# A change to a kernel

A Trainium2 kernel in raw Bass. Each change is traced through the code before it is run; then its result is given, and at the end why.

## The inputs

From the reference program:

~~~python
D_MODEL = 1024
BATCH = 1
SEQ = 1024
DEPTH = 1
CHUNK = 64
EPS = 1e-6
ROPE_THETA = 10000.0
GLA_HEADS = 4
GLA_DK = 64
GLA_DV = 128
GLA_GATE_RANK = 16
GLA_TAU = 16.0
DSA_HEADS = 4
DSA_HEAD_DIM = 128
IDX_HEADS = 4
IDX_DIM = 64
TOPK_MAX = 256
Q_BLOCK = 128
D_FF = 4 * D_MODEL
GLA_QK = GLA_HEADS * GLA_DK
GLA_V = GLA_HEADS * GLA_DV
DSA_Q = DSA_HEADS * DSA_HEAD_DIM
IDX_Q = IDX_HEADS * IDX_DIM
SPLITS = (GLA_QK, GLA_QK, GLA_V, GLA_GATE_RANK, GLA_V, DSA_Q, DSA_HEAD_DIM, DSA_HEAD_DIM, IDX_Q, IDX_DIM, IDX_HEADS)
D_IN = sum(SPLITS)
D_MIX = GLA_V + DSA_Q
kernel_name = 'hymba_gla_dsa_sandwich_block'
_drawn_inputs = setup_inputs
def setup_inputs(seed: int = 0) -> dict:
    key = jax.random.key(seed)
    ks = jax.random.split(key, 16)
    f32 = jnp.float32
    def gain(k, shape):
        return 1.0 + 0.02 * jax.random.normal(k, shape, f32)
    return {
        'x': jax.random.normal(ks[0], (BATCH, SEQ, D_MODEL), f32),
        'norm_mix_pre': gain(ks[1], (DEPTH, D_MODEL)),
        'w_in': jax.random.normal(ks[2], (DEPTH, D_MODEL, D_IN), f32) * D_MODEL ** -0.5,
        'gla_gate_w2': jax.random.normal(ks[3], (DEPTH, GLA_GATE_RANK, GLA_QK), f32) * GLA_GATE_RANK ** -0.5,
        'gla_gate_b': 0.1 * jax.random.normal(ks[4], (DEPTH, GLA_QK), f32),
        'gla_norm_w': gain(ks[5], (DEPTH, GLA_DV)),
        'idx_k_norm_w': gain(ks[6], (DEPTH, IDX_DIM)),
        'idx_k_norm_b': 0.02 * jax.random.normal(ks[7], (DEPTH, IDX_DIM), f32),
        'w_out': jax.random.normal(ks[8], (DEPTH, D_MIX, D_MODEL), f32) * D_MIX ** -0.5,
        'norm_mix_post': gain(ks[9], (DEPTH, D_MODEL)),
        'norm_ffn_pre': gain(ks[10], (DEPTH, D_MODEL)),
        'w_ff1': jax.random.normal(ks[11], (DEPTH, D_MODEL, D_FF), f32) * D_MODEL ** -0.5,
        'w_ff2': jax.random.normal(ks[12], (DEPTH, D_FF, D_MODEL), f32) * D_FF ** -0.5,
        'norm_ffn_post': gain(ks[13], (DEPTH, D_MODEL)),
    }
def setup_inputs(seed=0):
    import zlib
    import numpy as np
    out = dict(_drawn_inputs(seed))
    spreads = {}
    factors = {'gla_norm_w': 3.386,
     'idx_k_norm_w': 200.0,
     'idx_k_norm_b': 200.0,
     'norm_mix_post': 10.294,
     'norm_ffn_pre': 43.38,
     'norm_ffn_post': 54.207}
    for name, (base, spread) in spreads.items():
        noise = np.random.default_rng([zlib.crc32(name.encode()), seed]).standard_normal(out[name].shape)
        drawn = base * np.exp(spread * noise) if base else spread * noise
        out[name] = __import__('jax').numpy.asarray(drawn.astype(out[name].dtype))
    for name, factor in factors.items():
        out[name] = (out[name] * factor).astype(out[name].dtype)
    return out
~~~

## The kernel

This version passes the check below. Parts that the changes do not touch are left out, as marked.

~~~python
from contextlib import ExitStack
import numpy as np
import concourse.bass as bass
from concourse import mybir
F32 = mybir.dt.float32
F32R = mybir.dt.float32r
BF16 = mybir.dt.bfloat16
I32 = mybir.dt.int32
U8 = mybir.dt.uint8
I8 = mybir.dt.int8
ALU = mybir.AluOpType
ACT = mybir.ActivationFunctionType
AX = mybir.AxisListType
P = 128
S = 1024
D = 1024
ST = S // P
KT = D // P
HALF = 512
EPS = 1e-6
CHUNK = 64
GLA_HEADS, GLA_DK, GLA_DV, GATE_RANK, GLA_TAU = 4, 64, 128, 16, 16.0
DSA_HEADS, DSA_DIM = 4, 128
IDX_HEADS, IDX_DIM = 4, 64
TOPK = min(256, S // 4)
D_FF = 4 * D
ROPE_THETA = 10000.0
SPLITS = (256, 256, 512, 16, 512, 512, 128, 128, 256, 64, 4)
(OFF_GQ, OFF_GK, OFF_GV, OFF_GLR, OFF_GR, OFF_DQ, OFF_DK, OFF_DV, OFF_IQ, OFF_IK, OFF_IW) = (
    int(o) for o in np.cumsum((0,) + SPLITS[:-1]))
SMALL = 128 + IDX_DIM + IDX_HEADS
# ... lines 32 to 39 stand in the diff
GV_SLOTS = 3
GROUPS = D_FF // (4 * P)
def rope_rows(dim, heads_per_tile):
# ... lines 43 to 49 left out
def shape_constants():
    cos_d, sin_d, _, _ = rope_rows(DSA_DIM, 1)
    cos_i, sin_i, cos_k, sin_k = rope_rows(IDX_DIM, 2)
# ... lines 53 to 60 left out
def hybrid_block(nc, t_in, out):
    x_d = t_in["x"][0]
    w_in_d = t_in["w_in"][0].rearrange("(k p) n -> p k n", p=P)
# ... lines 64 to 72 left out
    with base:
        used = set()
        def sb_in(stack):
            def sb(name, shape, dtype=F32):
                assert name not in used
                used.add(name)
                return stack.enter_context(nc.sbuf_tensor(name, shape, dtype))
# ... lines 80 to 82 left out
        sb = sb_in(base)
        ps = base.enter_context(nc.psum_tensor("ps", [P, 8, HALF], F32))
# ... lines 85 to 89 left out
        half_neg = sb("half_neg", [P, 8])
        STAT_A, STAT_R, STAT_M, STAT_X, STAT_F = 0, 8, 16, 24, 32
        att = ExitStack()
        sb = sb_in(att)
        rope_mem = ExitStack()
        sb = sb_in(rope_mem)
# ... lines 96 to 101 left out
        sb = sb_in(att)
        ring_hi = sb("ring_hi", [P, RING_A, 1024], F32R)
        ring_lo = sb("ring_lo", [P, RING_A, 1024], F32R)
        scores = sb("scores", [P, 4608 + P])
# ... lines 106 to 124 left out
        sb = sb_in(gate_mem)
        cum = sb("cum", [P, 2, S])
        gate_mem.close()
        sb = sb_in(att)
        q_bd = sb("q_bd", [P, 2, 4, P])
        attn_m = sb("attn_m", [P, 2, 4, P])
# ... lines 131 to 137 stand in the diff
        idx = ExitStack()
        sb = sb_in(idx)
        iq = sb("iq", [P, 2, S])
# ... lines 141 to 144 left out
        ikw = sb("ikw", [P, ST, IDX_DIM + IDX_HEADS])
        iw = sb("iw", [P, ST, IDX_HEADS])
        ik_stat = sb("ik_stat", [P, 4, ST])
        ik_w = sb("ik_w_sb", [P, IDX_DIM])
        ik_b = sb("ik_b_sb", [P, IDX_DIM])
        idx2 = ExitStack()
        sb = sb_in(idx2)
        relu_s = sb("relu_s", [P, 4, HALF])
        idx2.close()
        sb = sb_in(idx)
# ... lines 155 to 159 left out
        glr = sb("glr", [GATE_RANK, S])
# ... lines 161 to 165 left out
        sb = sb_in(gla)
        q_dec = sb("q_dec", [P, 2, S])
        k_inv = sb("k_inv", [P, 2, S])
        k_end = sb("k_end", [P, 2, S])
        k_nat = sb("k_nat", [P, ST, 256])
        gv = sb("gv", [P, GV_SLOTS, HALF])
        gr = sb("gr", [P, 2, HALF])
# ... lines 173 to 182 left out
        sb = sb_in(dsa)
# ... lines 184 to 194 left out
        sb = sb_in(op)
# ... lines 196 to 206 left out
        sb = sb_in(ffn)
# ... lines 208 to 211 left out
        acc = sb("acc", [P, ST, D])
        h_act = sb("h_act", [P, 2, HALF])
        w_fpost = sb("w_fpost", [P, D])
        x1_in = sb("x1_in", [P, 2, D])
        sq_junk2 = sb("sq_junk2", [P, D], BF16)
        ffn.close()
        names = """consts_loaded small_loaded x_loaded0 x_loaded1 x_loaded2 raw_loaded0 raw_loaded1
            w_hi weights_split
# ... lines 220 to 226 stand in the diff
            rope_in0 rope_in1 rope_step roped logit_ready masked exp_done p_norm pt_ready pt_evac dsa_out
            out_ready out_evac x_res0 x_res1 x1_ready x1_out0 x1_out1 x1_norm
# ... lines 229 to 236 stand in the diff
            SO.append(SO[-1] + (b + 1) * P)
        SO[7] = SO[6] + S
        PIECES = [(b, c, min(HALF, (b + 1) * P - c)) for b in range(2, 8) for c in range(0, (b + 1) * P, HALF)]
        def ring(u):
            if u >= U_OUT + 4:
                return wx_hi[:, u - U_OUT - 4, :], wx_lo[:, u - U_OUT - 4, :]
            return ring_hi[:, u % RING_A, :], ring_lo[:, u % RING_A, :]
        def raw_landed(u):
            slot, total = u % 2, 0
            for v in range(slot, u + 1, 2):
                total += 32 if v in (U_SMALL, U_SMALL + 1) else 16
            return slot, total
        raw_sem = [q["raw_loaded0"], q["raw_loaded1"]]
        FFN_RAW_BASE = [raw_landed(U_FFN - 2)[1], raw_landed(U_FFN - 1)[1]]
        gv_sem = [q["gv_loaded0"], q["gv_loaded1"], q["gv_loaded2"]]
        gr_sem = [q["gr_loaded0"], q["gr_loaded1"]]
        silu_out = [q["silu_out0"], q["silu_out1"]]
# ... lines 254 to 259 stand in the diff
        LAST_PROJ_JOB, PROJ_BEFORE_GQ, jobs = {}, None, 0
        FIRST_PROJ_JOB = {}
        for step in STEPS:
            if step[0] == "iq":
                jobs += 4
                for u in (U_IQ, U_IQ + 1):
                    LAST_PROJ_JOB[u], FIRST_PROJ_JOB[u] = jobs, 0
# ... lines 267 to 273 stand in the diff
            elif step[0] in ("small", "gv", "gr"):
                if step == ("gr",):
                    GR_JOB = jobs
                jobs += ST
                first, units = {"small": (U_SMALL, 2), "gv": (U_GV, 4), "gr": (U_GR, 4)}[step[0]]
# ... lines 279 to 286 stand in the diff
            sp.dma_start(ident[:], t_in["ident"]).then_inc(q["consts_loaded"], 16)
            sp.dma_start(w_pre[:], t_in["norm_mix_pre"].to_broadcast([P, D])).then_inc(q["consts_loaded"], 16)
            for s in range(3):
                sp.dma_start(x_in[:, s, :], x_d[s * P:(s + 1) * P, :]).then_inc(x_sem[s], 16)
# ... lines 291 to 296 left out
            def load_unit(u):
# ... lines 298 to 300 left out
                if u in (U_SMALL, U_SMALL + 1):
                    k0 = 4 * (u - U_SMALL)
                    dst = raw[:, u % 2, 0:4 * SMALL].rearrange("p (k n) -> p k n", k=4)
# ... lines 304 to 317 stand in the diff
            load_unit(0)
            load_unit(1)
            for s in range(3, ST):
                sp.wait_ge(q["xn_ready"], s - 2)
                sp.dma_start(x_in[:, s % 3, :], x_d[s * P:(s + 1) * P, :]).then_inc(x_sem[s % 3], 16)
            load_unit(2)
            load_unit(3)
            sp.wait_ge(q["turn_ready"], 2 * ST)
            sp.dma_start(ik_w[:], t_in["idx_k_norm_w"].to_broadcast([P, IDX_DIM])).then_inc(q["tables_i"], 16)
            sp.dma_start(ik_b[:], t_in["idx_k_norm_b"].to_broadcast([P, IDX_DIM])).then_inc(q["tables_i"], 16)
# ... lines 328 to 332 left out
            for r in range(4):
                o = r ^ 1
                sp.dma_start(iq_sw[32 * r:32 * r + 32, :, :], iq[32 * o:32 * o + 32, :, :]).then_inc(q["iq_swapped"], 16)
# ... lines 336 to 350 left out
            for n in range(ST):
                if n >= GV_SLOTS:
                    sp.wait_ge(q["o_ready"], n - GV_SLOTS + 1)
                sp.dma_start(gv[:, n % GV_SLOTS, :], gv_raw[n * P:(n + 1) * P, :]).then_inc(gv_sem[n % GV_SLOTS], 16)
                if n >= 2:
                    sp.wait_ge(q["og_ready"], n - 1)
                sp.dma_start(gr[:, n % 2, :], gr_silu[n * P:(n + 1) * P, :]).then_inc(gr_sem[n % 2], 16)
# ... lines 358 to 370 left out
            sp.dma_start(w_post[:], t_in["norm_mix_post"].to_broadcast([P, D])).then_inc(q["consts2"], 16)
            sp.dma_start(w_fpre[:], t_in["norm_ffn_pre"].to_broadcast([P, D])).then_inc(q["consts2"], 16)
# ... lines 373 to 380 left out
            def load_ffn(g):
                for j in range(UNITS_PER_GROUP):
                    sp.wait_ge(q["weights_split"], g * UNITS_PER_GROUP + (U_FFN + j - 1))
# ... lines 384 to 395 left out
            sp.dma_start(w_fpost[:], t_in["norm_ffn_post"].to_broadcast([P, D])).then_inc(q["consts2"], 16)
# ... lines 397 to 407 left out
        def _(pe):
# ... lines 409 to 411 left out
            def turn(src, bank, waits):
                for s_, v_ in waits:
                    pe.wait_ge(s_, v_)
                for i in range(4):
                    m = pe.transpose(ps[:, bank, i * P:(i + 1) * P], src[:, i * P:(i + 1) * P], ident[:])
                m.then_inc(q["turn_ready"], 1)
                n_turn[0] += 1
            pe.wait_ge(q["consts_loaded"], 32)
# ... lines 420 to 426 stand in the diff
                pe.matmul(out_ap, a_hi, b_lo, start=False, stop=False)
                return pe.matmul(out_ap, a_lo, b_hi, start=False, stop=last)
# ... lines 429 to 437 left out
            def t_half(u, hh):
# ... lines 439 to 441 left out
                sl = slice(hh * HALF, (hh + 1) * HALF)
# ... lines 443 to 446 left out
            def natural(u, units, n):
                per = KT // units
                for s in range(ST):
                    bank = proj_bank()
                    for k in range(KT):
# ... lines 452 to 455 left out
                        sl = slice(s * P, (s + 1) * P)
                        m = three(ps[:, bank, 0:n], act_hi[:, k, sl], act_lo[:, k, sl], w_hi, w_lo, k == 0, k == KT - 1)
# ... lines 458 to 464 left out
            for half in range(2):
# ... lines 466 to 468 left out
                for u in (U_IQ, U_IQ + 1):
                    t_half(u, half)
            for step in STEPS:
# ... lines 472 to 478 stand in the diff
                elif kind == "gv":
                    natural(U_GV, 4, HALF)
                elif kind == "gr":
                    natural(U_GR, 4, HALF)
                elif kind == "gates":
                    pe.wait_ge(q["small_loaded"], 80)
                    pe.wait_ge(q["proj_evac"], n_proj[0])
                    for t in range(2):
                        for hh in range(2):
                            bank = aux_bank()
                            pe.matmul(ps[:, bank, :], gate_w2[:, t * P:(t + 1) * P], glr[:, hh * HALF:(hh + 1) * HALF],
                                      start=True, stop=True).then_inc(q["aux_ready"], 1)
                elif kind == "ikt":
# ... lines 492 to 498 left out
                elif kind == "scores":
                    pe.wait_ge(q["ik_ready"], 2)
                    pe.wait_ge(q["aux_evac"], n_aux[0])
                    for b, c, w in PIECES:
                        for h in range(IDX_HEADS):
                            bank = aux_bank()
                            rows = slice(64 * (h % 2), 64 * (h % 2) + 64)
# ... lines 506 to 512 stand in the diff
                            for i in range(4):
                                c = (4 * hh + i) * P
                                m = pe.transpose(ps[:, bank, i * P:(i + 1) * P], k_end[:, t, c:c + P], ident[:])
# ... lines 516 to 521 stand in the diff
                    pe.wait_ge(q["attn_evac"], n - 1)
                for c in range(2):
                    for t in range(2):
                        cols = slice(n * P + 64 * c, n * P + 64 * c + 64)
                        m = pe.matmul(ps[64 * c:64 * c + 64, n % 2, t * P:(t + 1) * P], k_inv[:, t, cols],
                                      q_bd[:, n % 2, 2 * t:2 * t + 2, 64 * c:64 * c + 64], start=True, stop=True)
# ... lines 528 to 540 left out
            def gla_o(n):
# ... lines 542 to 553 left out
                m.then_inc(q["o_ready"], 1)
# ... lines 555 to 619 left out
            for dh in range(2):
                u = U_OUT + 4 * dh
                for s in range(ST):
# ... lines 623 to 625 left out
                    for k in range(KT):
# ... lines 627 to 629 left out
                        sl = slice(s * P, (s + 1) * P)
# ... lines 631 to 638 left out
            def ffn_group(g, first):
                for j in range(4):
                    pe.wait_ge(q["weights_split"], g * UNITS_PER_GROUP + (U_FFN + j + 1))
                    w_hi, w_lo = (r[:, j, :].rearrange("p (k n) -> p k n", k=KT) for r in (ff_hi, ff_lo))
                    for hh in range(2):
# ... lines 644 to 646 left out
                        sl = slice(hh * HALF, (hh + 1) * HALF)
# ... lines 648 to 651 left out
                for s in range(ST):
                    for dh in range(2):
# ... lines 654 to 656 left out
                        for k in range(4):
                            if i == 0:
                                pe.wait_ge(q["weights_split"], g * UNITS_PER_GROUP + (U_FFN + 4 + k + 1))
# ... lines 660 to 662 left out
                            sl, dl = slice(s * P, (s + 1) * P), slice(dh * HALF, (dh + 1) * HALF)
# ... lines 664 to 670 left out
        def _(act):
# ... lines 672 to 674 left out
            def link(ins):
                act_seq[0] += 1
                ins.then_inc(q["act_chain"], 1)
                act.wait_ge(q["act_chain"], act_seq[0])
# ... lines 679 to 683 left out
            def w_hi(u):
# ... lines 685 to 689 left out
                act.copy(ring(u)[0][:, 0:w], raw[:, slot, 0:w]).then_inc(q["w_hi"], 1)
# ... lines 691 to 693 left out
            for s in range(ST):
# ... lines 695 to 697 left out
                sum_squares(junk8[:, 0:2 * D].bitcast(BF16), x_in[:, s % 3, :], stat[:, STAT_A + s:STAT_A + s + 1],
                            D ** -0.5).then_inc(q["stats_done"], 1)
# ... lines 700 to 720 left out
            def store(dram):
# ... lines 722 to 725 left out
                act.copy(stage[:, k % 2, :], ps[:, bank, :]).then_inc(q["proj_evac"], 1)
# ... lines 727 to 729 left out
            def count_scores():
                act.wait_ge(q["key_ready"], n["count"] + 1)
                for i in range(2):
                    c = act.activation(sign_junk[:, i, :], scores[:, SO[6 + i]:SO[6 + i] + S], ACT.Sign,
                                       bias=key[:, 4 + i:5 + i].bitcast(F32), scale=-1.0, accum_out=count[:, 4 + i:5 + i])
                c.then_inc(q["counted_act"], 1)
                n["count"] += 1
            def aux_next():
                act.wait_ge(q["aux_ready"], n["aux"] + 1)
# ... lines 739 to 744 stand in the diff
                    for hh in range(2):
                        for t in range(2):
                            bank = proj_next()
                            act.copy(iq[:, t, hh * HALF:(hh + 1) * HALF], ps[:, bank, :]).then_inc(q["proj_evac"], 1)
                elif kind == "small":
                    for s in range(ST):
                        bank = proj_next()
                        act.copy(v_sb[:, s, :], ps[:, bank, 0:P])
                        act.copy(ikw[:, s, :], ps[:, bank, P:SMALL]).then_inc(q["proj_evac"], 1)
                elif kind == "glr":
                    for hh in range(2):
                        bank = proj_next()
                        act.copy(glr[:, hh * HALF:(hh + 1) * HALF], ps[0:GATE_RANK, bank, :]).then_inc(q["proj_evac"], 1)
                elif kind == "dqk":
                    for hh in range(2):
                        store(qk_raw[step[1], :, hh * HALF:(hh + 1) * HALF])
# ... lines 761 to 788 left out
                elif kind == "gates":
                    act.wait_ge(q["pool_init"], 1)
                    for t in range(2):
                        for hh in range(2):
                            i = 2 * t + hh
                            bank = aux_next()
                            if i >= 2:
                                act.wait_ge(q["gate_sum"], i - 1)
# ... lines 797 to 801 left out
                            act.activation(gl, gl, ACT.Ln, bias=1.0).then_inc(q["gate_parts"], 1)
                elif kind == "ikt":
                    for hh in range(2):
                        bank = aux_next()
                        act.copy(ik_t[:, hh * HALF:(hh + 1) * HALF], ps[:, bank, :]).then_inc(q["aux_evac"], 1)
                elif kind == "scores":
                    act.wait_ge(q["cum_ready"], 2)
# ... lines 809 to 816 left out
                elif kind in ("gq", "gk"):
                    if kind == "gq" and step[1] == 0:
                        act.wait_ge(q["score_done"], 4 * len(PIECES))
                        act.wait_ge(q["gate_step"], 1)
                        for t in range(2):
                            act.activation(q_dec[:, t, :], cum[:, t, :], ACT.Exp, scale=-1.0 / GLA_TAU).then_inc(q["gate_exp"], 1)
                            act.activation(k_inv[:, t, :], cum[:, t, :], ACT.Exp, scale=1.0 / GLA_TAU).then_inc(q["gate_exp"], 1)
                            act.activation(k_end[:, t, :], k_end[:, t, :], ACT.Exp, scale=1.0 / GLA_TAU).then_inc(q["gate_exp"], 1)
                        last = cum[:].rearrange("p t (c i) -> p t c i", i=CHUNK)[:, :, :, CHUNK - 1]
                        act.activation(decay[:], last, ACT.Exp, scale=-1.0 / GLA_TAU).then_inc(q["gate_exp"], 1)
                    for hh in range(2):
                        i = 4 * (kind == "gk") + 2 * step[1] + hh
                        bank = proj_next()
                        if i >= 2:
                            act.wait_ge(q["kq_pool"], i - 1)
                        else:
                            act.wait_ge(stage_sem[i], 16 * STORES // 2)
# ... lines 834 to 852 stand in the diff
                    act.wait_ge(q["o_ready"], b - 1)
                bank = ps[:, b % 2, 0:256].rearrange("p (h i) -> p h i", h=4)
                for c in range(2):
                    r = slice(64 * c, 64 * c + 64)
                    i = act.copy(attn_m[r, b % 2, :, r], bank[r])
                i.then_inc(q["attn_evac"], 1)
            def gla_squares(b):
                act.wait_ge(q["o_ready"], b + 1)
# ... lines 861 to 863 left out
                    act.wait_ge(q["og_ready"], b - 1)
                for h in range(4):
                    i = sum_squares(gla_junk[:, h, :], ps[:, 4 + b % 2, h * P:(h + 1) * P], g_ms[:, b % 2, h:h + 1])
# ... lines 867 to 876 stand in the diff
                    gla_front(b + 1)
                if b + 2 < ST:
                    gla_q(b + 2)
# ... lines 880 to 882 left out
                if b < 4:
                    w_hi(U_OUT + b)
# ... lines 885 to 895 left out
            for b in range(ST):
                if b + 1 < ST:
                    dsa_exp(b + 1)
                for kt in range(b + 1):
                    j = n_pt[0]
                    act.wait_ge(q["pt_ready"], j + 1)
                    act.copy(prob_t[:, j % 3, :], ps[:, 4 + j % 2, :]).then_inc(q["pt_evac"], 1)
                    n_pt[0] += 1
                hi_of(act_hi[:, 4:8, b * P:(b + 1) * P], 6 + b % 2, q["dsa_out"], b + 1)
            def out_copy(j):
                dh, s = j // ST, j % ST
                act.wait_ge(q["out_ready"], j + 1)
                act.copy(mixed[:, s, dh * HALF:(dh + 1) * HALF], ps[:, j % 4, :]).then_inc(q["out_evac"], 1)
# ... lines 909 to 914 left out
            def x1_squares(s):
# ... lines 916 to 918 left out
                sum_squares(sq_junk[:], x1[:, s % 2, :], stat[:, STAT_X + s:STAT_X + s + 1],
                            D ** -0.5).then_inc(q["stats_done"], 1)
# ... lines 921 to 924 left out
            for s in range(ST + 2):
                if s < ST:
# ... lines 927 to 930 left out
                    sum_squares(sq_junk[:], mixed[:, s, :], stat[:, STAT_M + s:STAT_M + s + 1],
                                D ** -0.5).then_inc(q["stats_done"], 1)
# ... lines 933 to 936 left out
            def ff_w_hi(g, j):
                act.wait_ge(raw_sem[j % 2], g * 64 + (FFN_RAW_BASE[j % 2] + 16 * (j // 2 + 1)))
                act.copy(ff_hi[:, j, :], raw[:, j % 2, :]).then_inc(q["w_hi"], 1)
# ... lines 940 to 962 left out
            for s in range(ST):
# ... lines 964 to 966 left out
                sum_squares(sq_junk2[:], acc[:, s, :], stat[:, STAT_F + s:STAT_F + s + 1],
                            D ** -0.5).then_inc(q["stats_done"], 1)
        @block.gpsimd
        def _(pool):
            seq = [0]
            def link(ins):
                seq[0] += 1
                ins.then_inc(q["pool_chain"], 1)
                pool.wait_ge(q["pool_chain"], seq[0])
# ... lines 976 to 978 left out
            def split(u):
                slot = u % 2
                pool.wait_ge(q["w_hi"], u + 1)
                w = 4 * SMALL if u in (U_SMALL, U_SMALL + 1) else 1024
                hi, lo = ring(u)
                pool.tensor_tensor(lo[:, 0:w], raw[:, slot, 0:w], hi[:, 0:w].bitcast(F32), ALU.subtract).then_inc(q["weights_split"], 1)
            def split_due(u, job):
                while u < U_OUT and HI_AT_JOB[u] <= job:
                    split(u)
                    u += 1
                return u
            link(pool.memset(half_neg[:], -0.5))
            for s in range(ST):
                pool.wait_ge(q["stats_done"], s + 1)
                rsqrt(stat[:, STAT_R + s:STAT_R + s + 1], stat[:, STAT_A + s:STAT_A + s + 1]).then_inc(q["rstd_ready"], 1)
                if s in (4, 5):
                    split(s - 4)
            pool.wait_ge(q["small_loaded"], 80)
            pool.tensor_scalar(gate_nb[:], gate_b[:], -1.0, None, ALU.mult).then_inc(q["pool_init"], 1)
            for b in range(2):
                link(pool.memset(scores[:, SO[b]:SO[b + 1]], 0.0))
                link(pool.memset(scores[0:64, SO[b + 1] - 64:SO[b + 1]], NEG_BIG))
            for u in range(2, 4):
                split(u)
            pool.wait_ge(q["turn_ready"], 2 * ST)
            link(pool.memset(restart[:], 1.0))
            pool.memset(restart[:].rearrange("p (c i) -> p c i", i=CHUNK)[:, :, 0:1], 0.0).then_inc(q["pool_init"], 1)
            split(4)
            for u in range(5, U_GR):
                if u == 5:
                    pool.wait_ge(q["rstd_step"], 1)
                    link(pool.tensor_scalar(ik_stat[:, 2, :], ik_stat[:, 1, :], 1.0 / IDX_DIM, EPS, ALU.mult, ALU.add))
                    pool.tensor_tensor(ik_stat[:, 3, :], ik_stat[:, 2, :], half_neg[:], ALU.pow).then_inc(q["rstd_step"], 1)
                split(u)
            pool.wait_ge(q["cum_ready"], 2)
            pool.wait_ge(q["score_done"], 4 * len(PIECES))
            for t in range(2):
                c3 = cum[:, t, :].rearrange("p (c i) -> p c i", i=CHUNK)
                i = pool.tensor_tensor(k_end[:, t, :].rearrange("p (c i) -> p c i", i=CHUNK), c3,
                                       c3[:, :, CHUNK - 1:CHUNK].to_broadcast([P, S // CHUNK, CHUNK]), ALU.subtract)
                if t == 0:
                    link(i)
            i.then_inc(q["gate_step"], 1)
            u = U_GR
            for s in range(ST):
                e = s % 2
                u = split_due(u, GR_JOB + s)
                pool.wait_ge(q["silu_ln"], s + 1)
                pool.tensor_tensor(gr_relu[:, e, :], gr_relu[:, e, :], gr_ln[:, e, :], ALU.add).then_inc(q["silu_sum"], 1)
                g3 = gr_in[:, e, :].rearrange("p (h v) -> p h v", h=4)
                link(pool.tensor_tensor(g3, g3, gla_w[:].rearrange("p (o v) -> p o v", o=1).to_broadcast([P, 4, GLA_DV]),
                                        ALU.mult))
                pool.wait_ge(q["silu_exp"], s + 1)
                pool.tensor_tensor(gr_in[:, e, :], gr_in[:, e, :], gr_relu[:, e, :], ALU.mult).then_inc(q["silu_ready"], 1)
            for i in range(8):
                u = split_due(u, PROJ_BEFORE_GQ + i)
                is_k, t, hh = i // 4, (i // 2) % 2, i % 2
                sl = slice(hh * HALF, (hh + 1) * HALF)
                if i == 0:
                    pool.wait_ge(q["gate_exp"], 7)
# ... lines 1039 to 1046 stand in the diff
            link(pool.memset(q_bd[:], 0.0))
            pool.memset(attn_m[:], 0.0).then_inc(q["pool_init"], 1)
            def rope(b):
# ... lines 1050 to 1052 left out
                pool.tensor_tensor(a, a, cs[0], ALU.mult)
                link(pool.tensor_tensor(c, c, cs[1], ALU.mult))
                link(pool.tensor_tensor(a, a, c, ALU.add))
# ... lines 1056 to 1061 left out
            for b in range(ST):
# ... lines 1063 to 1067 left out
                pool.tensor_tensor(gs, gs, half_neg[:, 0:4], ALU.pow).then_inc(q["g_rstd"], 1)
# ... lines 1069 to 1083 left out
            def split_ffn(g):
                for j in range(UNITS_PER_GROUP):
                    pool.wait_ge(q["w_hi"], g * UNITS_PER_GROUP + (U_FFN + j + 1))
# ... lines 1087 to 1094 left out
        def _(dve):
            seq = [0]
            n_lo = [0]
            def link(ins):
                seq[0] += 1
                ins.then_inc(q["dve_chain"], 1)
                dve.wait_ge(q["dve_chain"], seq[0])
            def lo_of(k0, b, bank):
                dve.wait_ge(q["hi_done"], n_lo[0] + 1)
                sl = slice(b * P, (b + 1) * P)
                dve.tensor_tensor(act_lo[:, k0:k0 + 4, sl], ps[:, bank, :].rearrange("p (k n) -> p k n", k=4),
                                  act_hi[:, k0:k0 + 4, sl].bitcast(F32), ALU.subtract).then_inc(q["lo_done"], 1)
                n_lo[0] += 1
            dve.wait_ge(q["consts_loaded"], 32)
# ... lines 1109 to 1117 stand in the diff
                    for hh in range(2):
                        j = 2 * (s - 1) + hh
                        lo_of(4 * hh, s - 1, j % 4)
            dve.wait_ge(q["tables_i"], 96)
            dve.wait_ge(q["proj_evac"], 4 + ST)
            ik = ikw[:, :, 0:IDX_DIM]
            def per_row(i):
                return ik_stat[:, i, :].rearrange("p (s o) -> p s o", o=1).to_broadcast([P, ST, IDX_DIM])
            def per_col(w):
                return w[:].rearrange("p (o d) -> p o d", o=1).to_broadcast([P, ST, IDX_DIM])
            dve.tensor_scalar(iw[:], ikw[:, :, IDX_DIM:], float(IDX_HEADS ** -0.5 * IDX_DIM ** -0.5), None, ALU.mult)
            link(dve.tensor_reduce(ik_stat[:, 0, :], ik, AX.X, ALU.add))
            link(dve.tensor_scalar(ik_stat[:, 0, :], ik_stat[:, 0, :], 1.0 / IDX_DIM, None, ALU.mult))
            link(dve.tensor_tensor(ik_c[:], ik, per_row(0), ALU.subtract))
            link(dve.tensor_tensor(ik_q[:], ik_c[:], ik_c[:], ALU.mult))
            dve.tensor_reduce(ik_stat[:, 1, :], ik_q[:], AX.X, ALU.add).then_inc(q["rstd_step"], 1)
            dve.wait_ge(q["rstd_step"], 2)
# ... lines 1135 to 1150 left out
            dve.tensor_tensor(iq[:], iq[:], iq_sw[:], ALU.add).then_inc(q["ik_ready"], 1)
            dve.wait_ge(q["pool_init"], 2)
            for t in range(2):
                for hh in range(2):
                    i = 2 * t + hh
                    dve.wait_ge(q["gate_parts"], i + 1)
                    c = cum[:, t, hh * HALF:(hh + 1) * HALF]
                    dve.tensor_tensor(c, c, gate_l[:, i % 2, :], ALU.add).then_inc(q["gate_sum"], 1)
                dve.wait_ge(q["gate_sum"], 2 * t + 2)
                dve.tensor_tensor_scan(cum[:, t, :], restart[:], cum[:, t, :], 0.0, ALU.mult, ALU.add).then_inc(q["cum_ready"], 1)
            j = 0
            for b, c, w in PIECES:
                dst = scores[:, SO[b] + c:SO[b] + c + w]
                for h in range(IDX_HEADS):
                    dve.wait_ge(q["aux_evac"], AUX_BEFORE_SCORES + j + 1)
                    if h == 0:
                        dve.tensor_scalar(dst, relu_s[:, j % 4, 0:w], iw[:, b, 0:1], None, ALU.mult).then_inc(q["score_done"], 1)
                    else:
                        dve.wait_ge(q["score_done"], j)
                        dve.scalar_tensor_tensor(out=dst, in0=relu_s[:, j % 4, 0:w], scalar=iw[:, b, h:h + 1], in1=dst,
                                                 op0=ALU.mult, op1=ALU.add).then_inc(q["score_done"], 1)
# ... lines 1172 to 1184 left out
            def search_step(i, bit, flip):
# ... lines 1186 to 1189 left out
                dve.tensor_scalar(reject[:, 4:6], count[:, 4:6], float(S - 2 * TOPK), bit, ALU.is_gt,
                                  ALU.mult).then_inc(q["rejected"], 1)
# ... lines 1192 to 1201 left out
            def mask(b):
# ... lines 1203 to 1222 left out
                dve.tensor_scalar(sc, ties, 1.0, -NEG_BIG, ALU.subtract, ALU.mult).then_inc(q["mask_ready"], 1)
            def gla_states(b):
                dve.wait_ge(q["u_ready"], b + 1)
                for c in range(2):
# ... lines 1227 to 1229 left out
                    if m >= 3 and c == 1:
                        dve.wait_ge(q["o_ready"], (m - 3) // 2 + 1)
                    for t in range(2):
                        dve.scalar_tensor_tensor(out=state[:, (m + 1) % 4, t, :], in0=state[:, m % 4, t, :],
                                                 scalar=decay[:, t, m:m + 1], in1=ps[:, 2 + c, t * P:(t + 1) * P],
                                                 op0=ALU.mult, op1=ALU.add).then_inc(q["state_ready"], 1)
            def gla_out(b):
                dve.wait_ge(q["g_rstd"], b + 1)
                dve.wait_ge(gr_sem[b % 2], 16 * (b // 2 + 1))
                if b >= 2:
                    dve.wait_ge(q["turn_ready"], 2 * ST + b - 1)
# ... lines 1241 to 1246 left out
            dve.wait_ge(q["gate_exp"], 7)
# ... lines 1248 to 1261 left out
            def dsa_mask(b):
                w = (b + 1) * P
                for h in range(DSA_HEADS):
# ... lines 1265 to 1269 left out
                    src = ps[:, bank:bank + 2, :].rearrange("p a b -> p (a b)")[:, 0:w]
                    link(dve.tensor_tensor_reduce(prob[:, b % 2, h, 0:w], src, scores[:, SO[b]:SO[b] + w], 1.0, LOWEST,
                                                  ALU.add, ALU.max, p_max[:, b, h:h + 1]))
                    dve.tensor_scalar(p_bias[:, b, h:h + 1], p_max[:, b, h:h + 1], -(DSA_DIM ** -0.5), None,
                                      ALU.mult).then_inc(q["masked"], 1)
                    n_log[0] += 1
            def dsa_norm(b):
                w = (b + 1) * P
                for h in range(DSA_HEADS):
# ... lines 1279 to 1281 left out
                    dve.tensor_scalar(row, row, p_inv[:, b, h:h + 1], None, ALU.mult).then_inc(q["p_norm"], 1)
# ... lines 1283 to 1293 left out
            def post(s):
# ... lines 1295 to 1302 left out
                dve.tensor_tensor(x1[:, s % 2, :], m, x_res[:, s % 2, :], ALU.add).then_inc(q["x1_ready"], 1)
            def pre_ffn(s):
                dve.wait_ge(q["rstd_ready"], ST + 2 * s + 3 if s < ST - 1 else 3 * ST)
                if s >= 2:
                    dve.wait_ge(q["turn_ready"], 3 * ST + 2 * (s - 1))
                dve.scalar_tensor_tensor(out=x1n[:, s % 2, :], in0=x1[:, s % 2, :], scalar=stat[:, STAT_X + s:STAT_X + s + 1],
                                         in1=w_fpre[:], op0=ALU.mult, op1=ALU.mult).then_inc(q["x1_norm"], 1)
# ... lines 1310 to 1317 left out
            def lo_sq(g):
                for i in range(8):
# ... lines 1320 to 1322 left out
                    dve.tensor_tensor(r, r, r, ALU.mult).then_inc(q["raw_sq"], 1)
                    dve.wait_ge(q["raw_sq"], g * 8 + (i + 1))
                    dve.tensor_tensor(h_lo[dst], r, h_hi[dst].bitcast(F32), ALU.subtract).then_inc(q["h_lo_done"], 1)
            def add_up(g, i, first):
# ... lines 1327 to 1331 left out
                else:
                    dve.tensor_tensor(a, ps[:, 4 + i % 4, :], a, ALU.add).then_inc(q["acc_done"], 1)
# ... lines 1334 to 1345 left out
            for s in range(ST + 1):
# ... lines 1347 to 1349 left out
                if s >= 1:
# ... lines 1351 to 1356 left out
                    dve.tensor_tensor(a, a, x1_in[:, r % 2, :], ALU.add).then_inc(q["y_ready"], 1)
_INS = ["x", "norm_mix_pre", "w_in", "gla_gate_w2", "gla_gate_b", "gla_norm_w", "idx_k_norm_w", "idx_k_norm_b",
        "w_out", "norm_mix_post", "norm_ffn_pre", "w_ff1", "w_ff2", "norm_ffn_post"]
def kernel(**inputs):
# ... lines 1361 to 1366 left out
    for name, a in [(n, inputs[n]) for n in _INS] + list(shape_constants().items()):
        a = _np.ascontiguousarray(a)
        arrays[f"in_{name}_dram"] = a
        t_in[name] = nc.dram_tensor(f"in_{name}_dram", a.shape, _mybir.dt.from_np(a.dtype), kind="ExternalInput").ap()
# ... lines 1371 to 1374 left out
~~~

## The check

Each version is built for the chip and then run in the instruction-level simulator with its race detector on. The run must end, and the outputs must be finite and agree with the reference within bounds. A version can fail by a data race, a semaphore race, a deadlock, NaN or inf, wrong values, a read of memory that it has not written, or a refusal by the build. The simulator fills memory that was never written with NaN and refuses most reads of bytes that still belong to an earlier tile.

## Change 1, to the kernel above

~~~diff
--- before.py
+++ after.py
@@ -32,8 +32,8 @@
 KEY_BITS = 31
 NEG_BIG = -1.0e30
 LOWEST = -3.4028234663852886e38
-U_IQ, U_SMALL, U_GLR, U_DQ, U_DK, U_GR, U_GV, U_GQ, U_GK, U_OUT, U_FFN = (
-    0, 2, 4, 5, 9, 10, 14, 18, 20, 22, 30)
+U_IQ, U_SMALL, U_GLR, U_DQK, U_GR, U_GV, U_GQ, U_GK, U_OUT, U_FFN = (
+    0, 2, 4, (5, 6, 7, 12, 13), 8, 14, 18, 20, 22, 30)
 RING_A = 6
 RING_B = 8
 UNITS_PER_GROUP = 8
@@ -131,7 +131,7 @@
         phase_a = ExitStack()
         sb = sb_in(phase_a)
         x_in = sb("x_in", [P, 3, D])
-        x_nrm = sb("x_nrm", [P, 2, D])
+        x_nrm = sb("x_nrm", [P, 4, D])
         w_pre = sb("w_pre", [P, D])
         phase_a.close()
         sb = sb_in(att)
@@ -220,7 +220,7 @@
             stats_done rstd_step rstd_ready xn_ready turn_ready hi_done lo_done
             proj_ready proj_evac aux_ready aux_evac iq_swapped tables_i pool_init
             stage_out0 stage_out1 stage_out2 stage_written ik_ready relu_ready score_done
-            gate_parts gate_sum cum_ready gate_exp gate_step kq_raw kq_pool
+            gate_parts gate_sum cum_ready gate_exp gate_step k_end_ready kq_pool
             dve_chain counted rejected key_ready mask_ready act_chain pool_chain
             gv_loaded0 gv_loaded1 gv_loaded2 gr_loaded0 gr_loaded1 attn_ready attn_evac attn_masked qbd_ready u_ready state_ready o_ready
             silu_ln silu_sum silu_exp silu_ready silu_out0 silu_out1 counted_act g_sq g_rstd og_ready gla_turn
@@ -229,8 +229,8 @@
             raw_sq s1_ready h_relu h_hi_done h_lo_done s2_ready acc_done
             x1_back0 x1_back1 f_rstd y_ready y_out consts2""".split()
         q = {n: sem(n) for n in names}
-        STEPS = [("iq",), ("small",), ("glr",), ("gates",), ("dqk", 0), ("ikt",), ("dqk", 1),
-                 ("scores",), ("dqk", 2), ("dqk", 3), ("dqk", 4), ("gr",), ("gv",), ("gq", 0), ("gq", 1),
+        STEPS = [("iq",), ("small",), ("glr",), ("dqk", 0), ("gates",), ("ikt",), ("dqk", 1),
+                 ("scores",), ("dqk", 2), ("gr",), ("dqk", 3), ("dqk", 4), ("gv",), ("gq", 0), ("gq", 1),
                  ("gk", 0), ("gk", 1), ("kend",)]
         SO = [0, 128]
         for b in range(1, 8):
@@ -254,6 +254,8 @@
         stage_sem = [q["stage_out0"], q["stage_out1"]]
         x1_out = [q["x1_out0"], q["x1_out1"]]
         x_sem = [q["x_loaded0"], q["x_loaded1"], q["x_loaded2"]]
+        def T_UNIT(kind, i=0):
+            return U_DQK[i] if kind == "dqk" else {"glr": U_GLR, "gq": U_GQ, "gk": U_GK}[kind] + i
         STORES = 2 * 5 + ST
         PT_JOBS = sum(b + 1 for b in range(ST))
         AUX_BEFORE_SCORES = 4 + 2
@@ -267,7 +269,7 @@
             elif step[0] in ("glr", "dqk", "gq", "gk"):
                 if step == ("gq", 0):
                     PROJ_BEFORE_GQ = jobs
-                u = {"glr": U_GLR, "dqk": U_DQ, "gq": U_GQ, "gk": U_GK}[step[0]] + (step[1:] or (0,))[0]
+                u = T_UNIT(*step)
                 FIRST_PROJ_JOB[u] = jobs
                 jobs += 2
                 LAST_PROJ_JOB[u] = jobs
@@ -279,8 +281,6 @@
                 for u in range(first, first + units):
                     LAST_PROJ_JOB[u], FIRST_PROJ_JOB[u] = jobs, jobs - ST
         HI_AT_JOB = {u: max(FIRST_PROJ_JOB[u] - 6, LAST_PROJ_JOB.get(u - RING_A, 0)) for u in range(2, U_OUT)}
-        def T_UNIT(kind, i=0):
-            return {"iq": U_IQ, "glr": U_GLR, "dqk": U_DQ, "gq": U_GQ, "gk": U_GK}[kind] + i
         block = base.enter_context(nc.Block())
         @block.sync
         def _(sp):
@@ -304,14 +304,14 @@
                     sp.dma_start(dst[:, :, 0:128], w_in_d[:, k0:k0 + 4, OFF_DV:OFF_DV + 128]).then_inc(rs, 16)
                     sp.dma_start(dst[:, :, 128:SMALL], w_in_d[:, k0:k0 + 4, OFF_IK:OFF_IK + 68]).then_inc(rs, 16)
                     return
-                if U_GR <= u < U_GQ or u >= U_OUT:
-                    src, first, off = ((w_in_d, U_GR, OFF_GR) if u < U_GV else (w_in_d, U_GV, OFF_GV) if u < U_GQ
+                if U_GR <= u < U_GR + 4 or U_GV <= u < U_GV + 4 or u >= U_OUT:
+                    src, first, off = ((w_in_d, U_GR, OFF_GR) if u < U_GR + 4 else (w_in_d, U_GV, OFF_GV) if u < U_GQ
                                        else (w_out_d, U_OUT, 0) if u < U_OUT + 4 else (w_out_d, U_OUT + 4, HALF))
                     k0 = 2 * (u - first)
                     sp.dma_start(raw[:, u % 2, :].rearrange("p (k n) -> p k n", k=2),
                                  src[:, k0:k0 + 2, off:off + HALF]).then_inc(rs, 16)
                     return
-                off = (OFF_IQ + P * u if u < 2 else OFF_GLR if u == U_GLR else OFF_DQ + P * (u - U_DQ) if u < U_GR
+                off = (OFF_IQ + P * u if u < 2 else OFF_GLR if u == U_GLR else OFF_DQ + P * U_DQK.index(u) if u in U_DQK
                        else OFF_GQ + P * (u - U_GQ) if u < U_GK else OFF_GK + P * (u - U_GK))
                 sp.dma_start(raw[:, u % 2, :].rearrange("p (k n) -> p k n", k=KT),
                              w_in_d[:, :, off:off + P]).then_inc(rs, 16)
@@ -420,7 +420,7 @@
             def turn_x(s):
                 for hh in range(2):
                     j = 2 * s + hh
-                    turn(x_nrm[:, s % 2, hh * HALF:(hh + 1) * HALF], j % 4,
+                    turn(x_nrm[:, s % 4, hh * HALF:(hh + 1) * HALF], j % 4,
                          [(q["xn_ready"], s + 1)] + ([(q["lo_done"], j - 3)] if j >= 4 else []))
             def three(out_ap, a_hi, a_lo, b_hi, b_lo, first, last):
                 pe.matmul(out_ap, a_hi, b_hi, start=first, stop=False)
@@ -472,7 +472,7 @@
                 kind = step[0]
                 if kind == "iq":
                     continue
-                if kind in ("iq", "glr", "dqk", "gq", "gk"):
+                if kind in ("glr", "dqk", "gq", "gk"):
                     t_tile(T_UNIT(*step))
                 elif kind == "small":
                     natural(U_SMALL, 2, SMALL)
@@ -506,7 +506,7 @@
                             pe.matmul(ps[:, bank, 0:w], iq[rows, h // 2, b * P:(b + 1) * P], ik_t[rows, c:c + w],
                                       start=True, stop=True).then_inc(q["aux_ready"], 1)
                 elif kind == "kend":
-                    pe.wait_ge(q["kq_pool"], 8)
+                    pe.wait_ge(q["k_end_ready"], 4)
                     for t in range(2):
                         for hh in range(2):
                             bank = aux_bank()
@@ -516,6 +516,7 @@
                             m.then_inc(q["aux_ready"], 1)
             pe.wait_ge(q["aux_evac"], n_aux[0])
             pe.wait_ge(q["proj_evac"], n_proj[0])
+            pe.wait_ge(q["kq_pool"], 8)
             def gla_attn(n):
                 pe.wait_ge(q["qbd_ready"], n + 1)
                 if n >= 2:
@@ -739,6 +740,14 @@
                 bank = n["aux"] % 4
                 n["aux"] += 1
                 return bank
+            def gla_q(b):
+                if b >= 2:
+                    act.wait_ge(q["o_ready"], b - 1)
+                for r in range(2):
+                    rows = slice(64 * r, 64 * r + 64)
+                    i = act.copy(q_bd[rows, b % 2].rearrange("p (t h) i -> p t h i", t=2)[:, :, r, :],
+                                 q_dec[rows, :, b * P:(b + 1) * P])
+                i.then_inc(q["qbd_ready"], 1)
             for step in STEPS:
                 kind = step[0]
                 if kind == "iq":
@@ -834,19 +843,15 @@
                         act.activation(stage[:, i % 2, :], ps[:, bank, :], ACT.Copy,
                                        scale=GLA_DK ** -0.5 if kind == "gq" else 1.0).then_inc(q["proj_evac"], 1)
                 elif kind == "kend":
+                    act.wait_ge(q["pool_init"], 3)
+                    act.wait_ge(q["kq_pool"], 4)
+                    gla_q(0)
+                    gla_q(1)
                     for t in range(2):
                         for hh in range(2):
                             bank = aux_next()
                             act.copy(k_nat[:, 4 * hh:4 * hh + 4, t * P:(t + 1) * P],
                                      ps[:, bank, :].rearrange("p (s n) -> p s n", s=4)).then_inc(q["aux_evac"], 1)
-            def gla_q(b):
-                if b >= 2:
-                    act.wait_ge(q["o_ready"], b - 1)
-                for r in range(2):
-                    rows = slice(64 * r, 64 * r + 64)
-                    i = act.copy(q_bd[rows, b % 2].rearrange("p (t h) i -> p t h i", t=2)[:, :, r, :],
-                                 q_dec[rows, :, b * P:(b + 1) * P])
-                i.then_inc(q["qbd_ready"], 1)
             def gla_front(b):
                 act.wait_ge(q["attn_ready"], b + 1)
                 if b >= 2:
@@ -867,10 +872,6 @@
                 i.then_inc(q["g_sq"], 1)
             def gla_hi(b):
                 hi_of(act_hi[:, 0:4, b * P:(b + 1) * P], 6 + b % 2, q["turn_ready"], 2 * ST + b + 1)
-            act.wait_ge(q["pool_init"], 3)
-            act.wait_ge(q["kq_pool"], 4)
-            gla_q(0)
-            gla_q(1)
             gla_front(0)
             for b in range(ST):
                 if b + 1 < ST:
@@ -1039,8 +1040,8 @@
                 pool.wait_ge(q["proj_evac"], PROJ_BEFORE_GQ + i + 1)
                 g = stage[:, i % 2, :]
                 if is_k:
-                    pool.tensor_tensor(k_inv[:, t, sl], k_inv[:, t, sl], g, ALU.mult)
-                    pool.tensor_tensor(k_end[:, t, sl], k_end[:, t, sl], g, ALU.mult).then_inc(q["kq_pool"], 1)
+                    pool.tensor_tensor(k_end[:, t, sl], k_end[:, t, sl], g, ALU.mult).then_inc(q["k_end_ready"], 1)
+                    pool.tensor_tensor(k_inv[:, t, sl], k_inv[:, t, sl], g, ALU.mult).then_inc(q["kq_pool"], 1)
                 else:
                     pool.tensor_tensor(q_dec[:, t, sl], q_dec[:, t, sl], g, ALU.mult).then_inc(q["kq_pool"], 1)
             pool.wait_ge(q["gate_step"], 1)
@@ -1109,9 +1110,9 @@
             for s in range(ST + 1):
                 if s < ST:
                     dve.wait_ge(q["rstd_ready"], s + 1)
-                    if s >= 2:
-                        dve.wait_ge(q["turn_ready"], 2 * (s - 1))
-                    dve.scalar_tensor_tensor(out=x_nrm[:, s % 2, :], in0=x_in[:, s % 3, :],
+                    if s >= 4:
+                        dve.wait_ge(q["turn_ready"], 2 * (s - 3))
+                    dve.scalar_tensor_tensor(out=x_nrm[:, s % 4, :], in0=x_in[:, s % 3, :],
                                              scalar=stat[:, STAT_R + s:STAT_R + s + 1], in1=w_pre[:],
                                              op0=ALU.mult, op1=ALU.mult).then_inc(q["xn_ready"], 1)
                 if s >= 1:
~~~

### Trace

1. Hunks in order.
 - Constants: `U_DQ`, `U_DK` become the tuple `U_DQK = (5, 6, 7, 12, 13)`. `U_GR` moves from 10 to 8; `U_GV` stays 14, `U_GQ` 18, `U_GK` 20, `U_OUT` 22.
 - `x_nrm` grows from 2 to 4 slots, with matching indices in `turn_x` and in the DVE loop.
 - Semaphore `kq_raw` becomes `k_end_ready`.
 - `STEPS`: ("dqk", 0) moves ahead of gates, and ("gr",) ahead of ("dqk", 3).
 - `T_UNIT` moves up and is used in the job loop.
 - `load_unit`: range tests and offsets change.
 - PE: kend waits `k_end_ready` 4, with `kq_pool` 8 moved after the aux and proj waits.
 - ACT: `gla_q` is defined earlier; `gla_q(0)`, `gla_q(1)` and their waits move into kend.
 - Pool: `k_end` is multiplied before `k_inv`, with an increment on each.

2. `load_unit`. For u = 8..11, `U_GR <= u < U_GR + 4` holds, giving `k0 = 2 * (u - 8)` and OFF_GR. Units 12 and 13 fall to the last form, with `U_DQK.index(u)` 3 and 4: OFF_DQ + 384 and OFF_DQ + 512. The second equals OFF_DK, since dq is 512 wide. Units 14..17 take OFF_GV. The addresses are right.

3. `x_nrm`. The DVE write of s = 4 goes to slot 0 after `turn_ready` 2, that is, both turns of s = 0. For s = 7 the slot is 3 and the wait is 8, the turns of s = 0..3. PE reads `s % 4` after `xn_ready` s + 1. Slots and waits agree. The tile grows by 8 KiB per partition in `phase_a`, which is closed before later tiles. The other tiles are partly left out, so no total can be formed.

4. `k_end_ready`. Pool does i = 4..7 with one increment each on `k_end`, so the value 4 means that all four halves have landed. PE's kend transposes read only `k_end`. `k_inv` is read by `gla_attn`, after `pe.wait_ge(q["kq_pool"], 8)`: 4 from q and 4 from k. Ordering closes for both.

5. ACT's kend. `gla_q(0)` needs `q_bd` zeroed (`pool_init` 3) and `q_dec` final (`kq_pool` 4). Could `pool_init` 3 wait on ACT's kend? Pool reaches that memset after its eight-iteration loop, which needs `proj_evac` up to `PROJ_BEFORE_GQ + 8`. ACT supplies those in gq and gk, ahead of kend. PE's kend transposes wait on Pool and on nothing from ACT's kend. No cycle here.

6. Job numbers under the new `STEPS`. iq 0..3, small 4..11, glr 12..13, dqk0 14..15, (gates, ikt: none), dqk1 16..17, (scores: none), dqk2 18..19, gr 20..27, dqk3 28..29, dqk4 30..31, gv 32..39, gq from 40. `GR_JOB` is 20 and `PROJ_BEFORE_GQ` is 40. Unit numbers rise in step order, so the ring is consumed in order.

7. `HI_AT_JOB[u] = max(FIRST_PROJ_JOB[u] - 6, LAST_PROJ_JOB.get(u - RING_A, 0))`.
 - u = 7: max(18 - 6, 4) = 12.
 - u = 8: max(20 - 6, LAST[2] = 12) = 14.
 - u = 9: max(14, LAST[3] = 12) = 14.
 - u = 10: max(14, LAST[4] = 14) = 14.
 - u = 11: max(14, LAST[5] = 16) = 16.
 - u = 12: 22; u = 13: 24; u = 14..17: 28.

 In the earlier version gr was units 10..13 starting at job 24, so units 10, 11 and 12 were due at 18 and unit 13 at 20. Job 18 was the first job of ("dqk", 2), which stood after ("scores",). The gr units now come due at 14 and 16, both before scores.

8. Who frees the raw slots for these units? `raw` has two slots, `u % 2`, so units 8 and 10 share slot 0. `split(u)` reads `raw[:, slot, 0:w]`, so unit 10 may be loaded only after split(8). The gate in `load_unit` is left out, but the slot reuse requires it, and `load_ffn` shows the form: `sp.wait_ge(q["weights_split"], g * UNITS_PER_GROUP + (U_FFN + j - 1))`, which is u - 1. For u = 10 that is `weights_split` 9, the end of split(8).

9. When does Pool run split(8)? The early loop is `for u in range(5, U_GR)`. With U_GR = 8 it covers 5, 6, 7, where it used to cover 5..9. Then come `pool.wait_ge(q["cum_ready"], 2)` and `pool.wait_ge(q["score_done"], 4 * len(PIECES))`, and only after them `u = U_GR` and `split_due(u, GR_JOB + s)`. At job 20 that call would split 8..11. So split(8) follows all score pieces.

10. What does `score_done` need? DVE increments it after `dve.wait_ge(q["aux_evac"], AUX_BEFORE_SCORES + j + 1)`. Those evacuations into `relu_s` are ACT's work in its scores step. `cum_ready` needs `gate_parts`, incremented in ACT's gates step. So Pool cannot reach split(8) until ACT has passed gates and scores.

11. Does ACT ask for unit 10 before scores? ACT's `w_hi(u)` copies `raw[:, slot, 0:w]` into the ring and must wait for the unit's landing. The lines that call it during projections are left out. `HI_AT_JOB` is the schedule for it, and Pool's `split_due` applies the same table with `HI_AT_JOB[u] <= job`.
 - Under that rule, at job 14 (first job of dqk0, now ahead of gates) ACT does w_hi(8), which needs split(6).
 - It then does w_hi(9), which needs split(7). Both splits are in Pool's early loop.
 - It then does w_hi(10), which waits for a load that waits for split(8).

 Even at one unit per job, units 8, 9 and 10 would fall at jobs 14, 15 and 16. Job 16 belongs to dqk1, still ahead of scores.

12. The cycle: ACT at w_hi(10) waits for `raw_loaded0`; SP waits for `weights_split` 9; Pool waits for `cum_ready` 2 or `score_done`; DVE waits for ACT's `gate_parts` or `aux_evac`. ACT's queue is strict FIFO by the Trainium skill's PSUM page, so gates and scores cannot overtake the blocked wait. Nothing else increments these semaphores.

13. Would the earlier version close the same way? There w_hi(10) and w_hi(11) at job 18 needed split(8) and split(9), both in the early loop. w_hi(12) needed split(10), after `score_done`, but ACT had already finished scores by job 18. No cycle, so this reading of the schedule agrees with a version that passes.

14. Remaining places. ("dqk", 0) ahead of gates leaves `AUX_BEFORE_SCORES = 4 + 2` unchanged, since dqk uses proj banks. `STORES` stays 18. The order of the qk_raw stores against their readers lies in lines left out.

15. Weighing. No finding among buffers, slots or counts in steps 2 to 5. The moved unit range shortens Pool's early split loop by two units and brings the gr units' hi copies ahead of scores. ACT then waits for a slot that only Pool can free after ACT's own later work. This depends on the order of instructions, not on timing, so every schedule meets it. The one unseen link is the exact call site of `w_hi`. The forecast is a deadlock.

Verdict before the run: it deadlocks (chance of passing: 10 in 100).

### Result

The version deadlocked.

~~~text
DeadlockException: Deadlock detected!
simulate(): machine quiescent with 28 timeline(s) still parked — deadlock:
  core 0 I-105: parked on SemWait { wait: SyncWait { sync_type: semaphore, id: 108, ant_name: Some("weights_split"), wait_mode: sem_ge_imm, wait_value: Some(9), wait_reg: None }, receive_overhead_ns: 0 }
  core 0 I-3968: parked on SemWait { wait: SyncWait { sync_type: semaphore, id: 105, ant_name: Some("raw_loaded0"), wait_mode: sem_ge_imm, wait_value: Some(112), wait_reg: None }, receive_overhead_ns: 4 }
  core 0 I-5206: parked on SemWait { wait: SyncWait { sync_type: semaphore, id: 132, ant_name: Some("cum_ready"), wait_mode: sem_ge_imm, wait_value: Some(2), wait_reg: None }, receive_overhead_ns: 8 }
  core 0 I-5658: parked on SemWait { wait: SyncWait { sync_type: semaphore, id: 130, ant_name: Some("gate_parts"), wait_mode: sem_ge_imm, wait_value: Some(1), wait_reg: None }, receive_overhead_ns: 7 }
[cut]
~~~

## Trying a fix

Steps 9 to 12 found it: `weights_split` 9 is split(8), `raw_loaded0` 112 is unit 10's landing, and `cum_ready` 2 and `gate_parts` 1 close the cycle. The message is cut thereafter. Pool must split units 8 and 9 before its score waits, then resume at unit 10.

~~~diff
--- before.py
+++ after.py
@@ -1006,5 +1006,5 @@
             pool.memset(restart[:].rearrange("p (c i) -> p c i", i=CHUNK)[:, :, 0:1], 0.0).then_inc(q["pool_init"], 1)
             split(4)
-            for u in range(5, U_GR):
+            for u in range(5, U_GR + 2):
                 if u == 5:
                     pool.wait_ge(q["rstd_step"], 1)
@@ -1021,5 +1021,5 @@
                     link(i)
             i.then_inc(q["gate_step"], 1)
-            u = U_GR
+            u = U_GR + 2
             for s in range(ST):
                 e = s % 2
~~~

Units 8 and 9 need only split(6) and split(7), so Pool can split them early and release units 10 and 11 before gates. Unit 12 is due at job 22, after scores, when Pool can reach split(10). Each split still happens once. The remaining risk is unit 16: split(14) now follows the gr loop because `HI_AT_JOB[14]` is 28, and a left-out SP order could depend on it. No memory is added, so passing is likely. Chance of passing: 80 in 100.

The patched version passed the check.

The run confirms that splitting units 8 and 9 early, then resuming at unit 10, breaks the cycle; the patched version was not run on a chip. It cures the fault and keeps the moved steps, unit numbers and four `x_nrm` slots. The order feared for unit 16, a guess at left-out lines, caused no hang. `U_GR + 2` is still tied to this numbering, so another change of `STEPS` would need it recounted.

## Why change 1 failed

The deciding rule is the code's own semaphore order: a split that another engine needs before its next step must not stand behind a wait which that step feeds. Before the change the early loop ran to 9, and units 10 to 12 were due at job 18, after scores. The Trainium skill's page on debugging hangs lists unsatisfiable semaphore waits as a cause, so a chip would hang too (not run).

The trace in hindsight. Steps 9 to 12 decided it and hold. Steps 8 and 11 rested on left-out lines, the gate in `load_unit` and the call site of `w_hi`, and the first message bears both out. Step 15 was therefore wrong to call the call site of `w_hi` the one unseen link: the gate in `load_unit` was another. The `gate_parts` wait also shows that ACT stopped before gates, so step 11's alternative of one unit per job, with unit 10 at job 16, did not occur. The `qk_raw` store order that step 14 left open lies in lines not shown; the patched version passed with it as it stands.

To carry over. When units or steps are renumbered in a kernel whose engines share a ring schedule, recompute when each unit comes due and check that every loop bounded by a unit constant still frees the slots that another engine needs before the loop's engine waits for work which that other engine does only after it has used those slots.
